# A change to a kernel

A Trainium2 kernel in Tile for eight cores. Each change is traced through the code before it is run; then its result is given, and at the end why.

## The inputs

From the reference program:

~~~python
D_MODEL = 1024
BATCH = 1
SEQ = 1024
DEPTH = 1
MIX_WIDTH = D_MODEL
C_CONV = MIX_WIDTH // 2
CONV_HEADS = 8
C_POOL = MIX_WIDTH - C_CONV
POOL_WINDOWS = (2, 4, 8, 16)
N_POOL_GROUPS = len(POOL_WINDOWS)
POOL_GROUP = C_POOL // N_POOL_GROUPS
CONV_K = 31
D_FF = ((8 * D_MODEL // 3 + 255) // 256) * 256
D_PLE = 256
EPS = 1e-6
kernel_name = "hybrid_conformer_conv_multiscale_pool_block"
_drawn_inputs = setup_float32
def setup_float32(seed: int = 0) -> dict:
    key = jax.random.key(0)
    ks = jax.random.split(key, 20)
    L, D = DEPTH, D_MODEL
    n = lambda k, shape, fan: jax.random.normal(k, shape, jnp.float32) * (fan ** -0.5)
    gain = lambda k, shape: 1.0 + 0.05 * jax.random.normal(k, shape, jnp.float32)
    return {
        "x": jax.random.normal(ks[0], (BATCH, SEQ, D), jnp.float32),
        "p": jax.random.normal(ks[1], (DEPTH, BATCH, SEQ, D_PLE), jnp.float32),
        "g_mix": gain(ks[2], (L, D)),
        "w_in": n(ks[3], (L, D, 2 * C_CONV + C_POOL), D),
        "conv_w": n(ks[4], (L, CONV_K, C_CONV), CONV_K),
        "conv_b": 0.02 * jax.random.normal(ks[5], (L, C_CONV), jnp.float32),
        "ln_g": gain(ks[6], (L, C_CONV)),
        "ln_b": 0.02 * jax.random.normal(ks[7], (L, C_CONV), jnp.float32),
        "pool_w": n(ks[8], (L, N_POOL_GROUPS, POOL_GROUP, POOL_GROUP), POOL_GROUP),
        "pool_scale": gain(ks[9], (L, C_POOL)),
        "w_out": n(ks[10], (L, MIX_WIDTH, D), MIX_WIDTH),
        "g_ffn": gain(ks[11], (L, D)),
        "w_gate_up": n(ks[12], (L, D, 2 * D_FF), D),
        "w_down": n(ks[13], (L, D_FF, D), D_FF),
        "g_ple_gate": gain(ks[14], (L, D)),
        "w_ple_gate": n(ks[15], (L, D, D), D),
        "w_ple_up": n(ks[16], (L, D_PLE, D), D_PLE),
        "g_ple_post": gain(ks[17], (L, D)),
        "g_final": gain(ks[18], (D,)),
    }
def setup_float32(seed=0):
    import zlib
    import numpy as np
    out = dict(_drawn_inputs(seed))
    spreads = {}
    factors = {'conv_b': 3.937, 'ln_b': 8.0, 'g_ple_gate': 8.0, 'g_ple_post': 3.139}
    for name, (base, spread) in spreads.items():
        noise = np.random.default_rng([zlib.crc32(name.encode()), seed]).standard_normal(out[name].shape)
        drawn = base * np.exp(spread * noise) if base else spread * noise
        out[name] = __import__('jax').numpy.asarray(drawn.astype(out[name].dtype))
    for name, factor in factors.items():
        out[name] = (out[name] * factor).astype(out[name].dtype)
    return out
def setup_inputs():
    return {k: jnp.asarray(v).astype(jnp.bfloat16) for k, v in setup_float32(0).items()}
~~~

## The kernel

This version passes the check below. Parts that the changes do not touch are left out, as marked.

~~~python
import numpy as np
from concourse import mybir, bass
from concourse.libnrt import PhysicalAddress, get_dma_mask_from_physical, logical_to_physical_core_id
from concourse.masks import make_identity
AF = mybir.ActivationFunctionType
OP = mybir.AluOpType
BF = mybir.dt.bfloat16
F32 = mybir.dt.float32
EPS = 1e-6
FF = 1408
NP = 11
OWN_FIRST = 3
HU = 32
# ... lines 14 to 20 stand in the diff
    c = np.zeros((8, 128, 64), np.float32)
    t = np.arange(16)
    for r in range(8):
        for g, w in enumerate((2, 4, 8, 16)):
            c[r, :, 16 * g:16 * (g + 1)] = (w / np.minimum(128 * r + t + 1, w))[None, :]
    return c
def _halo_mask():
    m = np.ones((8, 32, 1), np.float32)
    m[0] = 0.0
    return m
def kernel(tc, ins, outs):
    nc = tc.nc
    V, S, G, T = nc.vector, nc.scalar, nc.gpsimd, nc.tensor
    out = outs[0]
    x = ins["x"]
    mtab = nc.inline_tensor(_halo_mask(), name="mtab")
    ctab = nc.inline_tensor(_count_fix(), name="ctab")
    sync_info = mybir.DependencyInfo(mybir.DependencyClass.Sync, mybir.DependencyReason.DATA)
    ET = mybir.EngineType
    with tc.sbuf_pool(name="sb", bufs=1) as sb, \
            tc.tile_pool(name="ps", bufs=8, space=bass.MemoryType.PSUM) as pp, \
            tc.manual_schedule(engines={ET.PE, ET.DVE, ET.Activation, ET.Pool, ET.SP}):
        def bank(name, shape=(128, 512), dt=F32):
            return pp.tile(list(shape), dt, name=name, tag="bank")
        def st(shape, dt, name, **kw):
            return sb.tile(list(shape), dt, name=name, **kw)
        def load(o, i, eng=None):
            return (eng or nc.sync).dma_start(out=o, in_=i)
        def rows(ap):
            return ap.rearrange("(k p) f -> p k f", p=128)
        def mm(o, l, r, start, stop):
            T.matmul(o, l, r, start=start, stop=stop, skip_group_check=True)
        def addr(core):
            phys = logical_to_physical_core_id(core, 0, trn_type="TRN2")
            return phys, PhysicalAddress.from_phys(phys)
        def send(i, target, pairs):
            for arm in tc.SwitchCoreId([ET.Pool], n=128):
                r = arm.logical % 8
                to = target(r)
                if to is None:
                    continue
                me, _ = addr(arm.logical)
                phys, pa = addr(arm.logical - r + to)
                mask = 0xffff if phys // 2 == me // 2 else get_dma_mask_from_physical(me, phys)
                for dst, src in pairs:
                    cc.remote_dma(dst(r), src, remote_sem=cc.sems[i if isinstance(i, int) else i(r)], pid=pa.pnc, routing_id=pa.rid,
                                  dma_engine_mask=mask, local_sem=cc.sems[S_L])
                    sent[arm.logical] = sent.get(arm.logical, 0) + bin(mask).count("1")
        def incs(src_rank, dst_rank):
# ... lines 70 to 81 stand in the diff
            load(wab[i][:, ba, 4 * c:4 * c + 4, :], rows(ins["w_in"][0, 512 * c:512 * c + 512, 512 * ba + 256 * i:512 * ba + 256 * i + 256]), eng)
        load_ab(0, 1, 0, S)
        gmr = st((8, 128), BF, "gmr")
        load(gmr[:], ins["g_mix"][0].rearrange("(k p) -> k p", p=128), S)
        sa = st((124, 128), BF, "sa")
        load(sa[:], ins["conv_w"][0].rearrange("j (c p) -> (j c) p", p=128), S)
        S.preload_act_table(AF.Silu)
        wz = st((128, 512), BF, "wz")
        V.memset(wz[:], 0.0)
        ident = st((128, 128), BF, "ident")
        make_identity(nc, ident[:])
        nh = st((128, 2), F32, "nh")
        G.memset(nh[:], -0.5)
        wc2 = st((128, 2, 16, 4, 2), BF, "wc2")
        G.memset(wc2[:, :, 15, :, :], 0.0)
        W = HU + 128
        ux = st((128, 4, W), BF, "ux")
        uy = st((128, 4, W), BF, "uy")
        G.memset(ux[:, :, W - 1:W], 0.0)
        G.memset(uy[:, :, W - 1:W], 0.0)
        onesf = st((128, 128), F32, "onesf")
        V.memset(onesf[:], 1.0)
        onesb = st((128, 128), BF, "onesb")
        G.memset(onesb[:], 1.0)
        convb = st((128, 512), BF, "convb")
        G.memset(convb[:], 0.0)
        onesc = st((128, 1), BF, "onesc")
        V.memset(onesc[:], 1.0)
        hident = st((128, 128), BF, "hident")
        V.tensor_scalar(hident[:], ident[:], 0.5, None, OP.mult)
        hid2 = st((128, 64), BF, "hid2")
        V.tensor_tensor(hid2[:], hident[:, 0:64], hident[:, 64:128], OP.add)
        ssx = st((128, 2), F32, "ssx")
        V.memset(ssx[:], 1.0)
        warm = bank("warm")
        pgm = bank("pgm", (128, 8), BF)
        psw = bank("psw", (128, 124), BF)
        def warm_up(n=512):
            mm(warm[:, 0:n], wz[:, 0:128], wz[:, 0:n], True, True)
        for i in range(3):
            warm_up()
        pid = nc.partition_id()
        for i in range(2):
            warm_up()
        T.transpose(pgm[:], gmr[:], ident[0:8, 0:8])
        T.transpose(psw[:], sa[:], ident[0:124, 0:124])
        warm_up()
        hb = pid % 2
        xr = st((128, 1024), BF, "xr")
        xh = st((HU, 1024), BF, "xh")
        def load_x(i):
            load(xr[:, 512 * i:512 * i + 512], x[0, bass.ds(pid * 128, 128), 512 * i:512 * i + 512])
        load_x(0)
        load(xh[:], x[0, bass.ds((pid * 128 + 1024 - HU) % 1024, HU), :])
        load_x(1)
        wvv = st((128, 8, 512), BF, "wvv", tag="wv8")
        load_ab(0, 1, 1)
        load_ab(0, 0, 0)
        mask = st((HU, 1), F32, "mask")
        load(mask[:], mtab[bass.ds(pid, 1), :, :].rearrange("o p c -> (o p) c"))
        load_ab(0, 0, 1)
        for ba in (1, 0):
            for c in range(2):
                load_ab(1, ba, c)
        poolw = st((128, 4, 128), BF, "poolw")
        psb = st((128, 512), BF, "psb")
        sv = st((24, 128), BF, "sv")
        cons = st((128, 4, 16), F32, "cons")
        wout = st((128, 8, 1024), BF, "wout", tag="wo")
        def load_v(c):
            load(wvv[:, 4 * c:4 * c + 4, :], rows(ins["w_in"][0, 512 * c:512 * c + 512, 1024:1536]))
        def load_o(c):
            load(wout[:, 4 * c:4 * c + 4, :], rows(ins["w_out"][0, 512 * c:512 * c + 512, :]))
        load(convb[0:1, :], ins["conv_b"][:, :])
        load_v(0)
        load(sv[0:4, :], ins["ln_g"][0].rearrange("(k p) -> k p", p=128))
        load(sv[4:8, :], ins["ln_b"][0].rearrange("(k p) -> k p", p=128))
        load_v(1)
        load(sv[8:16, :], ins["g_ffn"][0].rearrange("(k p) -> k p", p=128))
        load(sv[16:24, :], ins["g_ple_gate"][0].rearrange("(k p) -> k p", p=128))
        load(psb[:], ins["pool_scale"][:, :].broadcast_to([128, 512]))
        load(poolw[:], ins["pool_w"][0].rearrange("g c d -> c g d"))
        load_o(1)
        load(cons[:], ctab[bass.ds(pid, 1), :, :].rearrange("o p (g t) -> (o p) g t", g=4))
        load_o(0)
        def rsq(dst, src, scale, f=1.0, n=1):
            tmp = st((128, n), F32, f"rq_{dst.name}")
            V.tensor_scalar(tmp[:], src, scale / (f * f), EPS / (f * f), OP.mult, OP.add)
            G.tensor_tensor(dst[:], tmp[:], nh[:, 0:n], OP.pow)
        gm = st((128, 8), F32, "gm")
        V.tensor_copy(gm[:], pgm[:])
        lo, hi = slice(0, 64), slice(64, 128)
        def taps(h):
            own, oth = (lo, hi) if h == 0 else (hi, lo)
            src = psw[own, :].rearrange("p (j c) -> p j c", c=4)
            V.tensor_copy(wc2[own, h, :, :, :], src[:, 0:31:2, :, None].broadcast_to([64, 16, 4, 2]))
            S.activation(wc2[oth, h, 0:15, :, :], src[:, 1:30:2, :, None].broadcast_to([64, 15, 4, 2]), AF.Copy)
        taps(1)
        hT = st((128, 8, W), BF, "hT")
        junk = st((128, 1024), BF, "junk")
        S.activation(junk[0:HU, :], xh[:], AF.Square, accum_out=ssx[0:HU, 1:2])
        S.activation(junk[:], xr[:], AF.Square, accum_out=ssx[:, 0:1])
        pt = [bank(f"pt{q}", (128, 4, W), BF) for q in range(2)]
        for q in range(2):
            for k in range(4 * q, 4 * q + 4):
                T.transpose(pt[q][:, k % 4, HU:], xr[:, 128 * k:128 * k + 128], ident[:])
            for k in range(4 * q, 4 * q + 4):
                T.transpose(pt[q][:, k % 4, 0:HU], xh[:, 128 * k:128 * k + 128], ident[0:HU, 0:HU])
# ... lines 190 to 192 left out
        for k in range(8):
            V.tensor_scalar(hT[:, k, :], pt[k // 4][:, k % 4, :], gm[:, k:k + 1], None, OP.mult)
# ... lines 195 to 197 left out
        diag = st((128, 4, 2, 16, 64), BF, "diag", tag="dg")
        wv = wc2[:].rearrange("p h m c o -> p c h m o")
        hi2 = hid2[:].rearrange("p (m o) -> p m o", o=2)
        def dg(e, c, h):
            e.tensor_tensor(diag[:, c, h].rearrange("p j (m o) -> p j m o", o=2),
                            hi2[:, None, :, :].broadcast_to([128, 16, 32, 2]),
                            wv[:, c, h, :, None, :].broadcast_to([128, 16, 32, 2]), OP.mult)
        dg1 = st((128, 128), F32, "dg1")
        dgh = st((HU, HU), F32, "dgh")
        V.tensor_scalar(dg1[:], ident[:], r1[:, 0:1], None, OP.mult)
        V.tensor_scalar(dgh[:], ident[0:HU, 0:HU], r1[0:HU, 1:2], mask[:, 0:1], OP.mult, OP.mult)
        dg(V, 0, 0)
        dg(V, 0, 1)
        for c in (1, 2, 3):
            dg(G, c, 1)
        pb = [bank(f"pb{i}", (128, 2, W)) for i in range(2)]
        pa = [bank(f"pa{i}", (128, 2, W)) for i in range(2)]
        pR1 = bank("pR1", (128, W))
        R1 = st((128, W), F32, "R1")
        def ab_mms(i, ba, k0=0, k1=8):
            p = (pa, pb)[ba][i]
            for k in range(k0, k1):
                for m in range(2):
                    mm(p[:, m, :], wab[i][:, ba, k, 128 * m:128 * m + 128], hT[:, k, :], k == 0 and m == 0, k == 7)
# ... lines 222 to 225 left out
        mm(pR1[:, HU:], onesf[:], dg1[:], True, True)
        mm(pR1[:, 0:HU], onesf[0:HU, :], dgh[:], False, True)
        S.activation(R1[:], pR1[:], AF.Copy)
# ... lines 229 to 234 left out
        R1b = R1[:, None, :].broadcast_to([128, 2, W])
        def u_tb(i):
            sl = slice(2 * i, 2 * i + 2)
            V.tensor_tensor(tb[:, sl, :], pb[i][:], R1b, OP.mult)
            S.activation(tb[:, sl, :], tb[:, sl, :], AF.Tanh, scale=0.5)
        def u_out(i, mid):
            sl = slice(2 * i, 2 * i + 2)
            V.tensor_tensor(ar[:, sl, :], pa[i][:], R1b, OP.mult)
            mid()
            for own, oth, t in ((slice(0, 64), slice(64, 128), ux), (slice(64, 128), slice(0, 64), uy)):
                V.scalar_tensor_tensor(t[own, sl, :], tb[own, sl, :], 1.0, ar[own, sl, :], OP.add, OP.mult)
                S.activation(t[oth, sl, 0:W - 1], t[own, sl, 1:W], AF.Copy)
# ... lines 247 to 249 left out
        dg(V, 1, 0)
        u_out(1, lambda: dg(V, 2, 0))
        dg(V, 3, 0)
        pv = [bank(f"pv{i}", (128, 2, E)) for i in range(2)]
        def v_mms(k0, k1):
            for k in range(k0, k1):
                for m in range(4):
                    mm(pv[m // 2][:, m % 2, :], wvv[:, k, 128 * m:128 * m + 128], hT[:, k, HU - HV:], k == 0 and m % 2 == 0, k == 7)
        py = [bank(f"py{i}", (128, 256)) for i in range(2)]
        bst = st((128, 2, 6), F32, "bst")
        mixT = st((128, 8, 128), BF, "mixT")
        def conv(c):
            p = py[c // 2]
            if c % 2 == 0:
                mm(p[:], onesb[:], convb[:, 128 * c:128 * c + 256], True, False)
            for h, t in ((0, ux), (1, uy)):
                o = 128 * (c % 2) + 64 * h
                for m in range(16):
                    mm(p[:, o:o + 64], t[:, c, 2 * m + 2:2 * m + 130], diag[:, c, h, m, :], False, m == 15)
        pw = st((128, 4, 128), BF, "pw")
        V.tensor_tensor(pw[:], poolw[:], psb[:].rearrange("p (g d) -> p g d", g=4), OP.mult)
        conv(0)
        v_mms(0, 8)
        conv(1)
        for i in range(2):
            V.tensor_tensor(v[:, 2 * i:2 * i + 2, :], pv[i][:], R1[:, None, HU - HV:].broadcast_to([128, 2, E]), OP.mult)
        s2 = st((128, 4, E), BF, "s2")
        s4 = st((128, 3, E), BF, "s4")
        V.tensor_tensor(s2[:, :, 1:E], v[:, :, 1:E], v[:, :, 0:E - 1], OP.add)
        V.tensor_tensor(s4[:, :, 3:E], s2[:, 1:4, 3:E], s2[:, 1:4, 1:E - 2], OP.add)
        chunks = [(0, 3), (3, 6), (6, 9), (9, 11)]
        wgu = []
        def load_gu(ci, n=1):
            a, b = chunks[ci]
            w = (b - a) * 128
            wgu.append(st((128, 2, 8, w), BF, f"wgu{a}", tag="w12", bufs=4))
            k = 8 // n
            return [load(wgu[ci][:, s, k * i:k * i + k], rows(ins["w_gate_up"][0, 128 * k * i:128 * k * (i + 1), bass.ds(hb * FF + (s * 2816 + a * 128), w)]))
                    for s in range(2) for i in range(n)]
        load_gu(0)
        gu1 = load_gu(1, 2)
        conv(2)
        psv = bank("psv", (128, 24), BF)
        T.transpose(psv[:], sv[:], ident[0:24, 0:24])
        cols = st((128, 24), F32, "cols")
        S.activation(cols[:], psv[:], AF.Copy)
        V.bn_stats(bst[:, 0, :], py[0][:])
        pq = bank("pq", (128, 4, 128))
        pq2 = bank("pq2", (128, 4, 128))
        for g in range(4):
            mm(pq2[:, g, :], pw[:, g, :], v[:, g, HV:], g == 0, True)
        vq = st((128, 4, 128), F32, "vq")
        S.activation(vq[:], pq2[:], AF.Copy)
        first = True
        for g, srcs in ((0, [s2[:, 0, HV:]]), (1, [s4[:, 0, HV:]]),
                        (2, [s4[:, 1, HV - 4 * i:E - 4 * i] for i in range(2)]),
                        (3, [s4[:, 2, HV - 4 * i:E - 4 * i] for i in range(4)])):
            for i, s in enumerate(srcs):
                mm(pq[:, g, :], pw[:, g, :], s, first, i == len(srcs) - 1)
                first = False
        V.tensor_tensor(pq[:, :, 0:16], pq[:, :, 0:16], cons[:], OP.mult)
        for g, w in enumerate((2, 4, 8, 16)):
            V.scalar_tensor_tensor(mixT[:, 4 + g, :], pq[:, g, :], 1.0 / w, vq[:, g, :], OP.mult, OP.subtract)
        conv(3)
        V.bn_stats(bst[:, 1, :], py[1][:])
        mv = st((128, 2), F32, "mv")
        V.bn_aggr(mv[:], bst[:])
        rl = st((128, 1), F32, "rl")
        rsq(rl, mv[:, 1:2], 1.0)
        LG, LB, GF, GP = 0, 4, 8, 16
        po = [bank(f"po{i}", (128, 2, 128)) for i in range(4)]
        for m in range(8):
            mm(po[m // 2][:, m % 2, :], xr[:, 128 * m:128 * m + 128], ident[:], m % 2 == 0, False)
        yn = st((128, 512), BF, "yn")
        za = st((128, 2, 128), BF, "za")
        pyt = [bank(f"pyt{i}", (128, 2, 128), BF) for i in range(2)]
        def q_part(k):
            for m in range(8):
                mm(po[m // 2][:, m % 2, :], wout[:, k, 128 * m:128 * m + 128], mixT[:, k, :], False, False)
        def yn_t(i):
            V.tensor_scalar(yn[:, 256 * i:256 * i + 256], py[i][:], mv[:, 0:1], rl[:, 0:1], OP.subtract, OP.mult)
            for c in range(2):
                T.transpose(pyt[i][:, c, :], yn[:, 256 * i + 128 * c:256 * i + 128 * c + 128], ident[:])
        for k in range(4, 7):
            q_part(k)
        yn_t(0)
        q_part(7)
        yn_t(1)
        for c in range(2):
            S.activation(mixT[:, c, :], pyt[0][:, c, :], AF.Silu, scale=cols[:, LG + c:LG + c + 1], bias=cols[:, LB + c:LB + c + 1])
        V.tensor_scalar(za[:, 1, :], pyt[1][:, 1, :], cols[:, LG + 3:LG + 4], cols[:, LB + 3:LB + 4], OP.mult, OP.add)
        V.tensor_scalar(za[:, 0, :], pyt[1][:, 0, :], cols[:, LG + 2:LG + 3], cols[:, LB + 2:LB + 3], OP.mult, OP.add)
        S.activation(mixT[:, 3, :], za[:, 1, :], AF.Silu)
        S.activation(mixT[:, 2, :], za[:, 0, :], AF.Silu)
        for k in range(2):
            q_part(k)
        for i in range(4):
# ... lines 347 to 353 stand in the diff
                g = cols[:, GF + m:GF + m + 1]
                if i % 2 == 0:
                    V.tensor_scalar(xg[:, 0, m, :], po[i][:, m % 2, :], g, None, OP.mult)
                else:
                    xgcp = S.activation(xg[:, 0, m, :], po[i][:, m % 2, :], AF.Copy, scale=g)
        pair = lambda r: r ^ 1
        send(S_X, pair, [(lambda r: xg[:, 1], xg[:, 0])])
# ... lines 361 to 367 stand in the diff
            for k in ks:
                lhs = wgu[ci][:, s, k, 128 * (i - a):128 * (i - a) + 128]
                if half is None:
                    mm(ps[:, s, :, :], lhs, xg[:, :, k, :], k == 0 and s == 0, k == 7)
# ... lines 372 to 377 stand in the diff
        for s in range(2):
            if s == 0:
                for i in range(OWN_FIRST):
                    gu_mm(i, s, 0, gub[i], range(4))
            for i in range(OWN_FIRST):
                gu_mm(i, s, 0, gub[i], range(4, 8) if s == 0 else range(8))
                if (s, i) == (1, 0):
                    pss = bank("pss", (128, 1))
                    for k in range(8):
                        mm(pss[:], sq[:, k, :], onesc[:], k == 0, k == 7)
                    r2 = st((128, 1), F32, "r2")
                    rsq(r2, pss[:], 1.0 / 1024)
                    dg2 = st((128, 128), F32, "dg2")
                    V.tensor_scalar(dg2[:], ident[:], r2[:, 0:1], None, OP.mult)
        def gate_load(ld, ins):
            tc.add_manual_dep(ld.ins, ins.ins.name, sync_info, reason="leave the queues free for the pair exchange")
        gate_load(gu1[1], xgcp)
        def late_loads():
# ... lines 396 to 419 stand in the diff
            if i in gub:
                ps = gub[i]
                for s in range(2):
                    gu_mm(i, s, 1, ps)
                    if (i, s) == (0, 0):
                        pR = bank("pR", (128, 128))
                        mm(pR[:], onesf[:], dg2[:], True, True)
# ... lines 427 to 433 stand in the diff
                    gu_mm(i, s, None, ps)
            t = st((128, 2, 256), BF, "gut", tag="gut", bufs=3)
# ... lines 436 to 603 stand in the diff
~~~

## The check

Each version is built for the chip and then run in the instruction-level simulator with its race detector on. The run must end, and the outputs must be finite and agree with the reference within bounds. A version can fail by a data race, a semaphore race, a deadlock, NaN or inf, wrong values, a read of memory that it has not written, or a refusal by the build. The simulator fills memory that was never written with NaN and refuses most reads of bytes that still belong to an earlier tile. Tile gives a tile its slot at its first write; tiles of one tag take their slots in the order in which the code first writes them, while other ready work may be reordered; a deadlock over slots is found when the kernel is built.

## Change 1, to the kernel above

~~~diff
--- before.py
+++ after.py
@@ -14,7 +14,7 @@
 HV = 16
 def input_shard_spec():
     return {
-        "p": (None, None, ("core_a", "core_b", "hbm"), None),
+        "p": (None, None, ("core_a", "core_b"), None),
         "w_down": (None, "hbm", None),
     }
 def _count_fix():
@@ -70,12 +70,12 @@
             return 16 if src_rank // 4 == dst_rank // 4 else 8
         xg = st((128, 2, 8, 128), BF, "xg")
         R2 = st((128, 2, 128), F32, "R2")
-        recv = st((128, 8, 128), BF, "recv")
-        fin = st((128, 8, 1024), BF, "fin")
+        recv = [st((128, 514), F32, f"recv{h}") for h in range(2)]
+        fin = st((128, 2, 4, 2, 257), F32, "fin")
         coll = tc.collective(replica_groups=[list(range(8))],
-                             shared_outs=[xg[:], R2[:], recv[:], fin[:]], sems=18)
+                             shared_outs=[xg[:], R2[:], recv[0][:], recv[1][:], fin[:]], sems=20)
         cc = coll.__enter__()
-        S_X, S_R, S_D, S_F, S_L = 0, 1, 2, (2, 9), 17
+        S_X, S_R, S_D, S_F, S_L = 0, 1, (2, 3, 4), (4, 11), 19
         sent = {}
         wab = [st((128, 2, 8, 256), BF, f"wab{i}", tag="w12", bufs=4) for i in range(2)]
         def load_ab(i, ba, c, eng=None):
@@ -347,7 +347,9 @@
             for k in range(2, 4):
                 for m in range(2 * i, 2 * i + 2):
                     mm(po[i][:, m % 2, :], wout[:, k, 128 * m:128 * m + 128], mixT[:, k, :], False, k == 3)
-        x1 = st((128, 8, 128), BF, "x1")
+        x1 = st((128, 2, 8, 128), BF, "x1")
+        G.memset(x1[:], 0.0)
+        x1f = x1[:].rearrange("p h m t -> p (h m t)")
         sq = st((128, 8, 128), BF, "sq")
         for i in range(4):
             for m in range(2 * i, 2 * i + 2):
@@ -361,7 +363,7 @@
         for i in (1, 3, 0, 2):
             S.activation(sq[:, 2 * i:2 * i + 2, :], po[i][:], AF.Square)
         for i in (0, 2, 1, 3):
-            V.tensor_copy(x1[:, 2 * i:2 * i + 2, :], po[i][:])
+            V.tensor_copy(x1f[:, bass.ds(hb * 1024 + 256 * i, 256)], po[i][:].rearrange("p m t -> p (m t)"))
         def gu_mm(i, s, half, ps, ks=range(8)):
             ci = next(c for c, (a, b) in enumerate(chunks) if a <= i < b)
             a = chunks[ci][0]
@@ -372,6 +374,7 @@
                 else:
                     mm(ps[:, s, half, :], lhs, xg[:, half, k, :], k == 0 and s == 0 and half == 0, k == 7)
         act = st((128, NP, 2, 128), BF, "act")
+        actf = act[:].rearrange("p k h t -> p (k h t)")
         gub = {}
         for i in range(OWN_FIRST):
             gub[i] = bank(f"gu{i}", (128, 2, 2, 128))
@@ -396,24 +399,24 @@
             gate_load(load_gu(2)[0], r2cp)
             load_gu(3)
             wdn = st((128, NP, 1024), BF, "wdn", tag="dg")
-            prow = st((128, 256), BF, "prow")
-            wpu = st((128, 2, 1024), BF, "wpu", tag="wv8")
-            wpg = st((128, 8, 1024), BF, "wpg", tag="wo")
+            prow = st((128, 2, 256), BF, "prow")
+            wpu = st((128, 2, 512), BF, "wpu", tag="wv8")
+            wpg = st((128, 8, 512), BF, "wpg", tag="wo")
             def load_dn(a, b):
                 load(wdn[:, a:b, :], rows(ins["w_down"][0, 128 * a:128 * b, :]))
-            def load_pg(c):
-                load(wpg[:, 4 * c:4 * c + 4, :], rows(ins["w_ple_gate"][0, 512 * c:512 * c + 512, :]))
+            half = bass.ds(hb * 512, 512)
             load_dn(0, 4)
-            load_pg(0)
             load_dn(4, 8)
             load_dn(8, 11)
-            load(prow[:], ins["p"][0, 0])
-            svl = st((16, 128), BF, "svl")
-            load(svl[0:8, :], ins["g_ple_post"][0].rearrange("(k p) -> k p", p=128))
-            load(svl[8:16, :], ins["g_final"].rearrange("(k p) -> k p", p=128))
-            load(wpu[:], rows(ins["w_ple_up"][0]))
-            load_pg(1)
-            return wdn, prow, wpu, wpg, svl
+            load(prow[:], ins["p"][0, 0].rearrange("(h t) c -> t h c", t=128))
+            load(wpu[:], rows(ins["w_ple_up"][0, :, half]))
+            for c in range(2):
+                load(wpg[:, 4 * c:4 * c + 4, :], rows(ins["w_ple_gate"][0, 512 * c:512 * c + 512, half]))
+            gpost = st((128, 512), BF, "gpost")
+            load(gpost[:], ins["g_ple_post"][:, half].broadcast_to([128, 512]))
+            gfin = st((128, 512), BF, "gfin")
+            load(gfin[:], ins["g_final"].rearrange("(o f) -> o f", o=1)[:, half].broadcast_to([128, 512]))
+            return wdn, prow, wpu, wpg, gpost, gfin
         cc.wait_inc(cc.sems[S_X], 16, acquire=[xg[:, 1]])
         R2b = R2[:].rearrange("p h t -> p (h t)")[:, None, :].broadcast_to([128, 2, 256])
         for i in range(NP):
@@ -427,7 +430,7 @@
                         r2cp = V.tensor_copy(R2[:, 0, :], pR[:])
                         send(S_R, pair, [(lambda r: R2[:, 1], R2[:, 0])])
                         cc.wait_inc(cc.sems[S_R], 16, acquire=[R2[:, 1]])
-                        wdn, prow, wpu, wpg, svl = late_loads()
+                        wdn, prow, wpu, wpg, gpost, gfin = late_loads()
             else:
                 ps = bank(f"gu{i}", (128, 2, 2, 128))
                 for s in range(2):
@@ -436,168 +439,184 @@
             V.tensor_tensor(t[:], ps[:].rearrange("p s h t -> p s (h t)"), R2b, OP.mult)
             sg = st((128, 256), BF, "sg", tag="sg", bufs=3)
             S.activation(sg[:], t[:, 0, :], AF.Silu)
-            V.tensor_tensor(act[:, i].rearrange("p h t -> p (h t)"), sg[:], t[:, 1, :], OP.mult)
-            if i >= 9:
-                for k in range(2 * (i - 9), 2 * (i - 9) + 2):
-                    V.tensor_scalar(wpg[:, k, :], wpg[:, k, :], cols[:, GP + k:GP + k + 1], None, OP.mult)
-        HALF = (slice(0, 64), slice(64, 128))
-        def fold(e_, k):
-            g = cols[:, GP + k:GP + k + 1]
-            if e_ is S:
-                S.activation(wpg[:, k, :], wpg[:, k, :], AF.Copy, scale=g)
+            for o, slot in ((0, hb), (1, 1 - hb)):
+                V.tensor_tensor(actf[:, bass.ds(256 * i + slot * 128, 128)], sg[:, 128 * o:128 * o + 128], t[:, 1, 128 * o:128 * o + 128], OP.mult)
+        def fold(k):
+            V.tensor_scalar(wpg[:, k, :], wpg[:, k, :], cols[:, GP + k:GP + k + 1], None, OP.mult)
+        def view(t):
+            return t[:].bitcast(BF)[:, 0:1024].rearrange("p (m t) -> p m t", m=8)
+        snd = [st((128, 514), F32, f"snd{h}") for h in range(2)]
+        x2T = [st((128, 8, 128), BF, f"x2T{h}") for h in range(2)]
+        pd = {}
+        def down(h, i, k0, k1):
+            if (h, i) not in pd:
+                pd[h, i] = bank(f"pd{h}{i}", (128, 4, 128))
+            for k in range(k0, k1):
+                for m in range(4):
+                    c = 512 * i + 128 * m
+                    mm(pd[h, i][:, m, :], wdn[:, k, c:c + 128], act[:, k, h, :], k == 0 and m == 0, k == NP - 1)
+        def take(h, i, m0=0, m1=4):
+            V.tensor_tensor(view(snd[h])[:, 4 * i + m0:4 * i + m1, :], pd[h, i][:, m0:m1, :], x1[:, h, 4 * i + m0:4 * i + m1, :], OP.add)
+        def meet(h, i):
+            q = slice(4 * i, 4 * i + 4)
+            V.tensor_tensor(x2T[h][:, q, :], view(snd[h])[:, q, :], view(recv[h])[:, q, :], OP.add)
+        sq2 = st((128, 8, 128), BF, "sq2")
+        def squares(h, i):
+            S.activation(sq2[:, 4 * i:4 * i + 4, :], x2T[h][:, 4 * i:4 * i + 4, :], AF.Square, scale=1.0 / 16)
+        down(0, 0, 0, 9)
+        down(0, 1, 0, 9)
+        ppT = bank("ppT", (128, 2, 2, 128), BF)
+        for h in range(2):
+            for k in range(2):
+                T.transpose(ppT[:, h, k, :], prow[:, h, 128 * k:128 * k + 128], ident[:])
+        pT = st((128, 2, 2, 128), BF, "pT")
+        V.tensor_copy(pT[:], ppT[:])
+        down(0, 0, 9, NP)
+        pe = [bank(f"pe{h}") for h in range(2)]
+        for h in range(2):
+            for k in range(2):
+                mm(pe[h][:], pT[:, h, k, :], wpu[:, k, :], k == 0, k == 1)
+            S.activation(junk[:, 0:512], pe[h][:], AF.Square, scale=1.0 / 16, accum_out=snd[0][:, 512 + h:513 + h])
+        down(0, 1, 9, NP)
+        take(0, 0)
+        take(0, 1)
+        send(S_D[0], pair, [(lambda r: recv[0][:], snd[0][:])])
+        cc.wait_inc(cc.sems[S_D[0]], 16, acquire=[recv[0][:]])
+        for k in range(8):
+            fold(k)
+        down(1, 0, 0, NP)
+        sse = st((128, 2), F32, "sse")
+        V.tensor_tensor(sse[:], snd[0][:, 512:514], recv[0][:, 512:514], OP.add)
+        V.tensor_scalar(sse[:], sse[:], 4 * EPS, None, OP.add)
+        re = st((128, 2), F32, "re")
+        G.tensor_tensor(re[:], sse[:], nh[:], OP.pow)
+        meet(0, 0)
+        squares(0, 0)
+        meet(0, 1)
+        squares(0, 1)
+        take(1, 0)
+        send(S_D[1], pair, [(lambda r: recv[1][:, 0:256], snd[1][:, 0:256])])
+        cc.wait_inc(cc.sems[S_D[1]], 16, acquire=[recv[1][:, 0:256]])
+        e = [st((128, 512), BF, f"e{h}") for h in range(2)]
+        for h in range(2):
+            V.scalar_tensor_tensor(e[h][:], pe[h][:], re[:, h:h + 1], gpost[:], OP.mult, OP.mult)
+        ce = [st((128, 512), BF, f"ce{h}") for h in range(2)]
+        x3gf = [st((128, 257), F32, f"x3gf{h}") for h in range(2)]
+        th = st((128, 512), BF, "th")
+        x3 = st((128, 512), BF, "x3")
+        ss4 = st((128, 2, 2), F32, "ss4")
+        ps3, r3, px, pg = {}, {}, {}, {}
+        GROUPS = ((0, 288), (288, 512))
+        def row_sums(h):
+            ps3[h] = bank(f"ps3{h}", (128, 1))
+            for m in range(8):
+                mm(ps3[h][:], sq2[:, m, :], onesc[:], m == 0, m == 7)
+            tmp = st((128, 1), F32, f"tmp3{h}")
+            V.tensor_scalar(tmp[:], ps3[h][:], 4 * EPS, None, OP.add)
+            r3[h] = st((128, 1), F32, f"r3{h}")
+            G.tensor_tensor(r3[h][:], tmp[:], nh[:, 0:1], OP.pow)
+        def x2_rows(h):
+            px[h] = bank(f"px{h}")
+            xf = x2T[h][:].rearrange("p m t -> p (m t)")
+            for m in range(4):
+                mm(px[h][:, 128 * m:128 * m + 128], xf[:, bass.ds(hb * 512 + 128 * m, 128)], ident[:], m == 0, True)
+        def gate(h, i, k0, k1):
+            a, b = GROUPS[i]
+            if (h, i) not in pg:
+                pg[h, i] = bank(f"pg{h}{i}", (128, b - a))
+            for k in range(k0, k1):
+                mm(pg[h, i][:], x2T[h][:, k, :], wpg[:, k, a:b], k == 0, k == 7)
+        def with_e(h, i):
+            q = slice(*GROUPS[i])
+            V.tensor_tensor(ce[h][:, q], px[h][:, q], e[h][:, q], OP.add)
+        def tanh(h, i):
+            S.activation(th[:, slice(*GROUPS[i])], pg[h, i][:], AF.Tanh, scale=r3[h][:, 0:1])
+        def add(h, i):
+            q = slice(*GROUPS[i])
+            V.tensor_tensor(th[:, q], th[:, q], e[h][:, q], OP.mult)
+            V.tensor_tensor(x3[:, q], th[:, q], ce[h][:, q], OP.add)
+        def square(h, i, on_s):
+            q = slice(*GROUPS[i])
+            acc = ss4[:, h, i:i + 1]
+            if on_s:
+                S.activation(junk[:, q], x3[:, q], AF.Square, scale=1.0 / 32, accum_out=acc)
             else:
-                V.tensor_scalar(wpg[:, k, :], wpg[:, k, :], g, None, OP.mult)
-        def w(t, k, m):
-            return t[:, k, 128 * m:128 * m + 128]
-        snd = st((128, 8, 128), BF, "snd")
-        pd = [bank(f"pd{i}", (128, 4, 128)) for i in range(2)]
-        for k in range(NP):
-            for m in range(4):
-                mm(pd[0][:, m, :], w(wdn, k, m), act[:, k, 1, :], k == 0 and m == 0, k == NP - 1)
-        S.activation(snd[:, 0:4, :], pd[0][:], AF.Copy)
-        ppT = bank("ppT", (128, 272), BF)
-        for k in range(2):
-            T.transpose(ppT[:, 128 * k:128 * k + 128], prow[:, 128 * k:128 * k + 128], ident[:])
-        T.transpose(ppT[:, 256:272], svl[:], ident[0:16, 0:16])
-        pT = st((128, 2, 128), BF, "pT")
-        V.tensor_copy(pT[:].rearrange("p k t -> p (k t)"), ppT[:, 0:256])
-        gl = st((128, 16), F32, "gl")
-        V.tensor_copy(gl[:], ppT[:, 256:272])
-        for m in range(4):
-            for k in range(NP):
-                mm(pd[1][:, m, :], w(wdn, k, 4 + m), act[:, k, 1, :], k == 0 and m == 0, k == NP - 1)
-        V.tensor_copy(snd[:, 4:7, :], pd[1][:, 0:3, :])
-        S.activation(snd[:, 7, :], pd[1][:, 3, :], AF.Copy)
-        send(S_D, pair, [(lambda r: recv[:], snd[:])])
-        pe = [bank(f"pe{i}", (128, 4, 128)) for i in range(2)]
-        for m in range(8):
-            for k in range(2):
-                mm(pe[m // 4][:, m % 4, :], w(wpu, k, m), pT[:, k, :], k == 0 and m % 4 == 0, k == 1)
-        sqe = st((128, 8, 128), BF, "sqe")
-        for i in range(2):
-            S.activation(sqe[:, 4 * i:4 * i + 4, :], pe[i][:], AF.Square, scale=1.0 / 16)
-        fold(V, 4)
-        fold(V, 5)
-        fold(S, 6)
-        fold(S, 7)
-        dgf = st((128, 8, 128), BF, "dgf")
-        for m in range(8):
-            G.tensor_scalar(dgf[:, m, :], ident[:], gl[:, 8 + m:9 + m], None, OP.mult)
-        cc.wait_inc(cc.sems[S_D], 16, acquire=[recv[:]])
-        x2T = st((128, 8, 128), BF, "x2T")
-        sq2 = st((128, 8, 128), BF, "sq2")
-        rx = st((128, 8, 128), BF, "rx")
-        ceT = st((128, 8, 128), BF, "ceT")
-        eT = st((128, 8, 128), BF, "eT")
-        t3 = st((128, 8, 128), BF, "t3")
-        th = st((128, 8, 128), BF, "th")
-        x3 = st((128, 8, 128), BF, "x3")
-        sq4 = st((128, 8, 128), BF, "sq4")
-        p2, ps3, pg, pf, R3 = {}, {}, {}, {}, {}
-        def down(h, m0, m1):
-            if h not in p2:
-                p2[h] = bank(f"p2{h}", (128, 8, 64))
-            for m in range(m0, m1):
-                for k in range(NP):
-                    mm(p2[h][:, m, :], w(wdn, k, m), act[:, k, 0, HALF[h]], k == 0 and m == 0, k == NP - 1)
-        def add_rx(h):
-            V.tensor_tensor(rx[:, :, HALF[h]], recv[:, :, HALF[h]], x1[:, :, HALF[h]], OP.add)
-        def residual(h, m0, m1):
-            V.tensor_tensor(x2T[:, m0:m1, HALF[h]], p2[h][:, m0:m1, :], rx[:, m0:m1, HALF[h]], OP.add)
-            S.activation(sq2[:, m0:m1, HALF[h]], x2T[:, m0:m1, HALF[h]], AF.Square, scale=1.0 / 16)
-        def with_e(h):
-            V.tensor_tensor(ceT[:, :, HALF[h]], eT[:, :, HALF[h]], x2T[:, :, HALF[h]], OP.add)
-        def row_sums(h):
-            ps3[h] = bank(f"ps3{h}", (128, 128))
-            for m in range(8):
-                mm(ps3[h][:, 0:64], onesb[:], sq2[:, m, HALF[h]], m == 0, m == 7)
-            tmp = st((128, 64), F32, f"tmp3{h}")
-            V.tensor_scalar(tmp[:], ps3[h][:, 0:64], 4 * EPS, None, OP.add)
-            R3[h] = st((128, 64), F32, f"R3{h}")
-            G.tensor_tensor(R3[h][:], tmp[:], nh[:, 0:1].broadcast_to([128, 64]), OP.pow)
-        def gate(h, m0, m1):
-            if h not in pg:
-                pg[h] = bank(f"pg{h}", (128, 8, 64))
-            for m in range(m0, m1):
-                for k in range(8):
-                    mm(pg[h][:, m, :], w(wpg, k, m), x2T[:, k, HALF[h]], k == 0 and m == 0, k == 7)
-        def post(h, m0, m1, sq_eng):
-            q = (slice(None), slice(m0, m1), HALF[h])
-            V.tensor_tensor(t3[q], pg[h][:, m0:m1, :], R3[h][:, None, :].broadcast_to([128, m1 - m0, 64]), OP.mult)
-            S.activation(th[q], t3[q], AF.Tanh)
-            V.tensor_tensor(th[q], th[q], eT[q], OP.mult)
-            V.tensor_tensor(x3[q], th[q], ceT[q], OP.add)
-            if sq_eng is S:
-                S.activation(sq4[q], x3[q], AF.Square)
-            else:
-                V.tensor_tensor(sq4[q], x3[q], x3[q], OP.mult)
-        def turn(h, m0, m1):
-            if h not in pf:
-                pf[h] = [bank(f"pf{h}{i}", (64, 4, 128)) for i in range(2)]
-            for m in range(m0, m1):
-                mm(pf[h][m // 4][:, m % 4, :], x3[:, m, HALF[h]], dgf[:, m, :], m % 4 == 0, True)
-            for m in range(m0, m1):
-                mm(ps3[h][0:64, 64:65], sq4[:, m, HALF[h]], onesc[:], m == 0, m == 7)
-        ob = st((64, 2, 1024), BF, "ob")
-        root = lambda r: 0 if r else None
-        def finish(h):
-            tmp = st((64, 1), F32, f"tmp4{h}")
-            V.tensor_scalar(tmp[:], ps3[h][0:64, 64:65], 1.0 / 1024, EPS, OP.mult, OP.add)
-            r4 = st((64, 1), F32, f"r4{h}")
-            G.tensor_tensor(r4[:], tmp[:], nh[0:64, 0:1], OP.pow)
-            S.activation(ob[:, h, 0:512], pf[h][0][:].rearrange("p m c -> p (m c)"), AF.Copy, scale=r4[:, 0:1])
-            V.tensor_scalar(ob[:, h, 512:1024], pf[h][1][:].rearrange("p m c -> p (m c)"), r4[:, 0:1], None, OP.mult)
-            send(lambda r: S_F[h] + r, root, [(lambda r: fin[HALF[h], r, :], ob[:, h, :])])
-        def store(h, groups):
-            for arm in tc.SwitchCoreId([ET.Pool, ET.SP], n=128):
-                if arm.logical % 8 == 0:
-                    load(out[0, HALF[h], :], ob[:, h, :])
-                    for a, b in groups:
-                        for r in range(a, b):
-                            cc.wait_inc(cc.sems[S_F[h] + r], incs(r, 0), acquire=[fin[HALF[h], r, :]])
-                        load(out[0, 128 * a:128 * b, :].rearrange("(r t) f -> t r f", t=128)[HALF[h]], fin[HALF[h], a:b, :])
-        down(0, 0, 4)
-        pse = bank("pse", (128, 128))
-        for m in range(8):
-            mm(pse[:], onesb[:], sqe[:, m, :], m == 0, m == 7)
-        tmpe = st((128, 128), F32, "tmpe")
-        V.tensor_scalar(tmpe[:], pse[:], 4 * EPS, None, OP.add)
-        Re = st((128, 128), F32, "Re")
-        G.tensor_tensor(Re[:], tmpe[:], nh[:, 0:1].broadcast_to([128, 128]), OP.pow)
-        down(0, 4, 8)
-        add_rx(0)
-        residual(0, 0, 4)
-        residual(0, 4, 8)
-        down(1, 0, 2)
-        def embed(m):
-            V.scalar_tensor_tensor(eT[:, m, :], pe[m // 4][:, m % 4, :], gl[:, m:m + 1], Re[:], OP.mult, OP.mult)
-        for m in range(4):
-            embed(m)
-        gate(0, 0, 2)
+                V.scalar_tensor_tensor(junk[:, 512 + q.start:512 + q.stop], x3[:, q], 1.0 / 1024, x3[:, q], OP.mult, OP.mult, accum_out=acc)
+        def scale_g(h, i):
+            q = slice(*GROUPS[i])
+            V.tensor_tensor(x3gf[h][:].bitcast(BF)[:, q], x3[:, q], gfin[:, q], OP.mult)
+        def ship(h, a, b):
+            send(lambda r: S_F[h] + r, lambda r: 0 if r else None, [(lambda r: fin[:, h, r // 2, r % 2, a:b], x3gf[h][:, a:b])])
+        def total(h):
+            V.scalar_tensor_tensor(x3gf[h][:, 256:257], ss4[:, h, 0:1], EPS / 2, ss4[:, h, 1:2], OP.add, OP.add)
+        down(1, 1, 0, 8)
         row_sums(0)
-        for m in range(4, 8):
-            embed(m)
-        gate(0, 2, 8)
-        with_e(0)
-        post(0, 0, 4, S)
-        add_rx(1)
-        post(0, 4, 8, S)
-        down(1, 2, 8)
-        residual(1, 0, 4)
-        turn(0, 0, 8)
-        residual(1, 4, 8)
-        finish(0)
-        gate(1, 0, 2)
+        down(1, 1, 8, NP)
+        for m in range(2, 4):
+            mm(pd[1, 1][:, m, :], ident[:], x1[:, 1, 4 + m, :], False, True)
+        S.activation(view(snd[1])[:, 6:8, :], pd[1, 1][:, 2:4, :], AF.Copy)
+        take(1, 1, 0, 2)
+        send(S_D[2], pair, [(lambda r: recv[1][:, 256:512], snd[1][:, 256:512])])
+        cc.wait_inc(cc.sems[S_D[2]], 16, acquire=[recv[1][:, 256:512]])
+        x2_rows(0)
+        gate(0, 0, 0, 8)
+        gate(0, 1, 0, 8)
+        meet(1, 0)
+        squares(1, 0)
+        with_e(0, 0)
+        tanh(0, 0)
+        with_e(0, 1)
+        add(0, 0)
+        square(0, 0, True)
+        scale_g(0, 0)
+        tanh(0, 1)
+        gate(1, 0, 0, 4)
+        gate(1, 1, 0, 4)
+        add(0, 1)
+        square(0, 1, False)
+        total(0)
+        scale_g(0, 1)
+        ship(0, 0, 257)
+        meet(1, 1)
+        squares(1, 1)
+        gate(1, 0, 4, 8)
+        x2_rows(1)
         row_sums(1)
-        with_e(1)
-        store(0, [(1, 4), (4, 8)])
-        gate(1, 2, 8)
-        for a, b in ((0, 3), (3, 6), (6, 8)):
-            post(1, a, b, V)
-            turn(1, a, b)
-        finish(1)
-        store(1, [(1, 2), (4, 6), (2, 4), (6, 8)])
+        gate(1, 1, 4, 8)
+        with_e(1, 0)
+        tanh(1, 0)
+        with_e(1, 1)
+        add(1, 0)
+        square(1, 0, False)
+        tanh(1, 1)
+        scale_g(1, 0)
+        ship(1, 0, GROUPS[0][1] // 2)
+        add(1, 1)
+        square(1, 1, False)
+        total(1)
+        scale_g(1, 1)
+        ship(1, GROUPS[0][1] // 2, 257)
         for arm in tc.SwitchCoreId([ET.Pool], n=128):
             cc.wait_inc(cc.sems[S_L], sent[arm.logical], block_collective=True,
-                        acquire_for_writing=[xg[:, 0], R2[:, 0], snd[:], ob[:]])
+                        acquire_for_writing=[xg[:, 0], R2[:, 0], snd[0][:], snd[1][:], x3gf[0][:], x3gf[1][:]])
+            if arm.logical % 8 == 0:
+                for h in range(2):
+                    for r in range(1, 8):
+                        cc.wait_inc(cc.sems[S_F[h] + r], (1 + h) * incs(r, 0), acquire=[fin[:, h, r // 2, r % 2, :]])
         coll.__exit__(None, None, None)
+        osb = st((128, 2, 4, 1024), BF, "osb", tag="dg")
+        r4 = st((128, 2, 4), F32, "r4")
+        with tc.If(pid == 0):
+            for h in range(2):
+                for q in (0, 2, 1, 3):
+                    src = [x3gf[h] if r == 0 else fin[:, h, q, r % 2] for r in (2 * q, 2 * q + 1)]
+                    rr = r4[:, h, q:q + 1]
+                    G.tensor_tensor(rr, src[0][:, 256:257], src[1][:, 256:257], OP.add)
+                    G.tensor_tensor(rr, rr, nh[:, 0:1], OP.pow)
+                    for s_ in range(2):
+                        o, i_ = osb[:, h, q, 512 * s_:512 * s_ + 512], src[s_][:, 0:256].bitcast(BF)
+                        if s_ == 0 and h == 0:
+                            S.activation(o, i_, AF.Copy, scale=rr)
+                        else:
+                            V.tensor_scalar(o, i_, rr, None, OP.mult)
+                    load(out[0, 128 * (2 * q + h):128 * (2 * q + h) + 128, :], osb[:, h, q, :])
~~~

### Trace

1. The diff, hunk by hunk.
- Shard spec: `p` is split over core_a and core_b only, 256 rows per pair.
- Shared tiles: `recv` becomes two (128, 514) F32 tiles, `fin` (128, 2, 4, 2, 257) F32; 20 semaphores, `S_D = (2, 3, 4)`, `S_F = (4, 11)`, `S_L = 19`.
- `x1` becomes (128, 2, 8, 128), zeroed on GpSimd, filled at a run-time offset.
- `actf` is a flat view of `act`, written at run-time offsets.
- `late_loads`: `prow` doubles, `wpu` and `wpg` shrink to 512 columns, `gpost` and `gfin` replace `svl`.
- Tail: new `snd[h]`, `x2T[h]`, banks `pd`, `pe`, `ps3`, `px`, `pg`; three pair sends; `ship` to rank 0; a final `tc.If(pid == 0)` with `osb` on tag "dg".

2. Semaphore numbers. Does `S_D[2] = 4` collide with `S_F[0] = 4`? `ship` uses `S_F[h] + r`, and its target `0 if r else None` skips r = 0. So h = 0 uses 5..11. For h = 1, 11 + r gives 12..18. Index 4 belongs to `S_D[2]` alone, 11 to (h = 0, r = 7) alone, and 19 is below 20. No index has two users.

3. Semaphore counts. Each pair send carries one DMA with mask 0xffff, waited with 16. `ship(0, 0, 257)` is one DMA, waited with `(1 + 0) * incs`. `ship(1, 0, 144)` and `ship(1, 144, 257)` are two DMAs on one semaphore, waited with `2 * incs`: 32 for ranks 1..3, 16 for ranks 4..7. The Trainium skill, DMA: Bandwidth & Descriptors, warns that a partial count on a shared semaphore can be filled by the later DMA. This wait takes the full sum, so only both transfers meet it. `sent` grows inside `send` and is read after the last `ship`.

4. `x1` and `act`. `x1f` offset `hb*1024 + 256*i`: hb = 0 gives 0..1023, hb = 1 gives 1024..2047, the last piece ending at 2048, the row's end. The other half keeps the memset zeros, so the residual enters the pair sum once. `actf` offset `256*i + slot*128`: i = 0, hb = 1 writes own tokens at 128 and the partner's at 0; i = 10 ends at 2816 = 11 × 256. Slot h is then token block h of the pair on both cores, both slots written for every i.

5. What is written in `snd[0]` before it is sent? The bf16 view covers `[0:1024]`, F32 columns 0..511. `take(0, 0)` writes m 0..3, `take(0, 1)` m 4..7. Columns 512 and 513 come from `accum_out=snd[0][:, 512 + h:513 + h]`. All 514 columns are written before `send(S_D[0], ...)`. `snd[1][:, 0:256]` is m 0..3 from `take(1, 0)`. Columns 256..511 are m 4..5 from `take(1, 1, 0, 2)` and m 6..7 from the ScalarE copy. Columns 512..513 of `snd[1]` and `recv[1]` are never read. Each `meet` follows the wait that acquires its range.

6. `x3gf[h]`, (128, 257) F32. The bf16 view gets 0..287 and 288..511 from `scale_g`, F32 columns 0..143 and 144..255; `total` writes 256. `ship(1, 0, 144)` follows `scale_g(1, 0)`, and the later writes touch 144..256 only, outside the bytes in flight. `fin[:, h, 0, 0]` stays unwritten, and the final block reads `x3gf[h]` for r = 0 in its place.

7. PSUM accumulation. The Trainium skill, PSUM — Partial Sum Buffer, states that a starting matmul clears the written-bits of its whole bank, and that a later matmul overwrites where a bit is clear. `pd[h, i]` is 512 fp32, one bank, started only at k = 0, m = 0; m = 1..3 overwrite, later k add. `down(0, 0, 9, NP)` resumes its own bank. The identity matmuls onto `pd[1, 1][:, 2:4]` have start False, the bits are set, so `x1[:, 1, 6:8]` is added. `px[h]` starts at m = 0 and fills disjoint columns. `pg` tiles of 288 and 224 columns each take a bank. VectorE and ScalarE both read `pd[1, 1]`; Tile serialises two engines on one bank of a tile.

8. PSUM slots, eight on tag "bank", in order of first write: pd00, pd01, ppT, pe0, pe1, pd10, pd11, ps30, then px0, pg00, pg01, pg10, pg11, px1, ps31. px0 is ninth; pd00 was freed by `take(0, 0)`. pg00 and pg01 find pd01 and ppT free; pg10, pg11, px1 find pe0, pe1, pd10 free after `e[h]` and `take(1, 0)`; ps31 finds pd11 free. Every release precedes the claim in program order. `osb` on "dg" is first written after the last `down` read of `wdn`; its 16 KiB fits the 22 KiB slot.

9. Scales. The sum of (pe/16)² over both halves is 4 × mean; with `4 * EPS`, `re` is 0.5/rms, so `e` is half the embedding. `r3` is likewise 0.5/rms, tanh(z/2) follows, and `th*e + (x2 + e)` equals x2 + emb × sigmoid(z). (x/32)² and x²/1024 agree; two `EPS / 2` terms sum to EPS. Output rows `128*(2q + h)` and columns `512*s_` match pair q, block h, half hb. The bf16 rounding of `snd` now includes the residual, a small added error.

10. Operand legality. `take`, `with_e` and the `e` op each read one PSUM tensor. GpSimd touches SBUF only. F32 rows viewed as bf16 stay element-aligned. One line differs: in `x2_rows`, `mm(px[h][...], xf[:, bass.ds(hb * 512 + 128 * m, 128)], ident[:], ...)`. `mm(o, l, r)` passes `l` as lhsT, so the stationary operand starts at an offset computed from `pid % 2`, a register value. The Trainium skill, TensorE: Matmul & The Clock Gate, states that a separate LDWEIGHTS instruction loads that operand. In the printed passing lines, run-time offsets appear only on the DRAM side of DMAs. The change adds them to VectorE outputs in SBUF (step 4) and to this weight load. The Trainium skill does not say whether LDWEIGHTS takes a register-held address. No printed line closes the question, so it stays open, and it is decided at build time, on every schedule.

11. Removed waits. `store` took with it the waits on `S_F` and its loads; the new loop on rank 0 acquires all 14 `fin` slices before `coll.__exit__`. The `S_L` wait now names `snd[0]`, `snd[1]` and both `x3gf`. `G.tensor_tensor(rr, rr, ...)` follows its producer on the same partitions, a dependency Tile tracks.

12. Weighing. Semaphores, written ranges, bank flags, slots and scales each closed on a printed line. Open are the register-addressed stationary operand in `x2_rows`, and, less so, the run-time VectorE destinations and the `tc.If` after the collective. The first is met at build, before any simulated fault. The evidence is indirect, and a pass remains plausible. The forecast is a refusal by the build at the `x2_rows` matmul.

Verdict before the run: the build refuses it (chance of passing: 40 in 100).

### Result

The version passed the check.

## Why change 1 passed

A near version was refused by the build:

~~~text
ValueError: I-2692: Engine Pool is invalid for TensorScalarPtr instruction. Must be DVE. A scalar_tensor_tensor runs only on the Vector engine (DVE), and the compiler refuses the program. Use nc.vector.scalar_tensor_tensor
~~~

From that version to this one:

~~~diff
--- before.py
+++ after.py
@@ -612,5 +612,6 @@
                     src = [x3gf[h] if r == 0 else fin[:, h, q, r % 2] for r in (2 * q, 2 * q + 1)]
                     rr = r4[:, h, q:q + 1]
-                    G.scalar_tensor_tensor(rr, src[0][:, 256:257], src[1][:, 256:257], nh[:, 0:1], OP.add, OP.pow)
+                    G.tensor_tensor(rr, src[0][:, 256:257], src[1][:, 256:257], OP.add)
+                    G.tensor_tensor(rr, rr, nh[:, 0:1], OP.pow)
                     for s_ in range(2):
                         o, i_ = osb[:, h, q, 512 * s_:512 * s_ + 512], src[s_][:, 0:256].bitcast(BF)
~~~

The close of the kernel needs (a + b) to the power −0.5 for each row, from the partial sums of the pair's two cores in column 256. The accepted form is two plain GpSimd instructions on SBUF operands: `G.tensor_tensor(rr, src[0][:, 256:257], src[1][:, 256:257], OP.add)`, then `G.tensor_tensor(rr, rr, nh[:, 0:1], OP.pow)`. The second is the form `rsq` already uses on that engine. The near version fused them into `G.scalar_tensor_tensor(...)`, and the build refused it as I-2692; that line is the only one that differs. The rule comes from the message: scalar_tensor_tensor runs only on the Vector engine. Every such call in the passing version is on `V`.

The other exposed place is the read of `fin` under `tc.If(pid == 0)`. The `cc.wait_inc` on a `fin` slice executes nothing by itself; it makes later accesses of the acquired slice wait for the count. `acquire=[fin[:, h, r // 2, r % 2, :]]` covers all 14 slices read, with `(1 + h) * incs(r, 0)` matching one `ship` for h = 0 and two for h = 1. Rank 0 reads `x3gf[h]` instead of its unwritten slice.

The stationary operand at `bass.ds(hb * 512 + 128 * m, 128)` was built and simulated without complaint; on a chip it is not run.

The trace in hindsight. Step 12 went wrong; step 10 only left the question open. Step 10 wrote "The Trainium skill does not say whether LDWEIGHTS takes a register-held address", and step 12 still turned that gap into "a refusal by the build". It assumed that an unstated permission is a refusal; no printed line supported that. An operand's start address can be held in a register, where the compiler does not check its alignment, and VectorE and ScalarE outputs at register-held offsets in PSUM have reached the chip. Neither fact covers LDWEIGHTS, but both weigh against a refusal. The offsets, 0..896 plus 128, stay within the 1024 of `xf`. With steps 2 to 9 closed, a pass followed.

Step 10 checked GpSimd for memory only, never for opcode. Step 11's "acquires all 14 `fin` slices before `coll.__exit__`" is a declaration; the later reads do the waiting. The counts recheck correctly.

To carry over. When a change adds instructions on GpSimd, check the opcode as well as the memory: scalar_tensor_tensor belongs to the Vector engine. A register-held offset on an SBUF operand that stays inside its tile is no ground by itself to forecast a refusal by the build.
